# A change to a kernel

A Trainium2 kernel in Tile. Each change is traced through the code before it is run; then its result is given, and at the end why.

## The inputs

From the reference program:

~~~python
D_MODEL = 1024
BATCH = 1
SEQ = 2048
DEPTH = 2
ROPE_THETA = 10000.0
EPS = 1e-6
BLOCK = 128
FOX_HEADS = 8
FOX_DIM = D_MODEL // 16
GLA_HEADS = 4
GLA_DK = D_MODEL // 16
GLA_DV = D_MODEL // 8
GLA_RANK = 16
GLA_TAU = 16.0
GLA_CHUNK = 64
RET_HEADS = 4
RET_DK = D_MODEL // 16
RET_DV = D_MODEL // 8
RET_CHUNK = 128
DIL_HEADS = 8
DIL_DIM = D_MODEL // 16
DIL_PATTERNS = ((128, 1), (512, 4), (2048, 16))
FOX_W = FOX_HEADS * FOX_DIM
GLA_KW = GLA_HEADS * GLA_DK
GLA_VW = GLA_HEADS * GLA_DV
EVEN_MIX = FOX_W + GLA_VW
EVEN_SIZES = (FOX_W, FOX_W, FOX_W, FOX_HEADS, GLA_KW, GLA_KW, GLA_VW, GLA_RANK, EVEN_MIX)
EVEN_IN = sum(EVEN_SIZES)
RET_KW = RET_HEADS * RET_DK
RET_VW = RET_HEADS * RET_DV
DIL_W = DIL_HEADS * DIL_DIM
ODD_MIX = RET_VW + DIL_W
ODD_SIZES = (RET_KW, RET_KW, RET_VW, DIL_W, DIL_W, DIL_W, ODD_MIX)
ODD_IN = sum(ODD_SIZES)
kernel_name = "hybrid_fox_gla_retnet_dilated"
F32 = jnp.float32
_drawn_inputs = setup_inputs
def setup_inputs(seed: int = 0) -> dict:
    key = jax.random.key(seed)
    ks = jax.random.split(key, 16)
    NE = (DEPTH + 1) // 2
    NO = DEPTH // 2
    nrm = lambda k, shape: jax.random.normal(k, shape, F32)
    return {
        "x": nrm(ks[0], (BATCH, SEQ, D_MODEL)),
        "norm_even": 1.0 + 0.02 * nrm(ks[1], (NE, D_MODEL)),
        "w_in_even": nrm(ks[2], (NE, D_MODEL, EVEN_IN)) * D_MODEL ** -0.5,
        "b_f_even": 3.0 + 0.5 * nrm(ks[3], (NE, FOX_HEADS)),
        "w_lr_even": nrm(ks[4], (NE, GLA_RANK, GLA_KW)) * GLA_RANK ** -0.5,
        "b_lr_even": 0.02 * nrm(ks[5], (NE, GLA_KW)),
        "gla_norm_even": 1.0 + 0.02 * nrm(ks[6], (NE, GLA_VW)),
        "w_out_even": nrm(ks[7], (NE, EVEN_MIX, D_MODEL)) * EVEN_MIX ** -0.5,
        "norm_odd": 1.0 + 0.02 * nrm(ks[8], (NO, D_MODEL)),
        "w_in_odd": nrm(ks[9], (NO, D_MODEL, ODD_IN)) * D_MODEL ** -0.5,
        "ret_gn_w_odd": 1.0 + 0.02 * nrm(ks[10], (NO, RET_VW)),
        "ret_gn_b_odd": 0.02 * nrm(ks[11], (NO, RET_VW)),
        "w_out_odd": nrm(ks[12], (NO, ODD_MIX, D_MODEL)) * ODD_MIX ** -0.5,
        "final_norm": 1.0 + 0.02 * nrm(ks[13], (D_MODEL,)),
    }
def setup_inputs(seed=0):
    import zlib
    import numpy as np
    out = dict(_drawn_inputs(seed))
    spreads = {}
    factors = {'b_lr_even': 8.0,
     'gla_norm_even': 6.07,
     'norm_odd': 4.018,
     'ret_gn_w_odd': 7.624,
     'ret_gn_b_odd': 7.688,
     'final_norm': 2.743}
    for name, (base, spread) in spreads.items():
        noise = np.random.default_rng([zlib.crc32(name.encode()), seed]).standard_normal(out[name].shape)
        drawn = base * np.exp(spread * noise) if base else spread * noise
        out[name] = __import__('jax').numpy.asarray(drawn.astype(out[name].dtype))
    for name, factor in factors.items():
        out[name] = (out[name] * factor).astype(out[name].dtype)
    return out
~~~

## The kernel

This version passes the check below. Parts that the changes do not touch are left out, as marked.

~~~python
import math
from contextlib import ExitStack
import concourse.bass as bass
import concourse.tile as tile
from concourse import mybir
F32 = mybir.dt.float32
F16 = mybir.dt.float16
BF16 = mybir.dt.bfloat16
I32 = mybir.dt.int32
AF = mybir.ActivationFunctionType
OP = mybir.AluOpType
AX = mybir.AxisListType
PSUM = bass.MemoryType.PSUM
DRAM = bass.MemoryType.DRAM
S = 2048
D = 1024
NT = 16
KT = 8
EPS = 1e-6
BIG = float(2.0 ** 100)
LN_P = 10.0 * math.log(2.0)
U_BUFS = 2
GLA_BUFS = 2
RET_BUFS = 3
# ... lines 25 to 30 stand in the diff
    def __init__(self, ctx, tc, cst):
        self.tc, self.nc = tc, tc.nc
        nc = self.nc
        self.const = ctx.enter_context(tc.tile_pool(name="const", bufs=1))
        self.small = ctx.enter_context(tc.tile_pool(name="small", bufs=4))
        self.wpool = ctx.enter_context(tc.tile_pool(name="wpool", bufs=2))
        self.raws = [self.wpool]
        self.slots, self.slot = self.wpool.tile([128, 2, 2, KT, 256], F16, name="w256", bufs=1), 0
        self.queue = nc.sync
        self.dram = ctx.enter_context(tc.tile_pool(name="dram", bufs=1, space=DRAM))
        self.psum = ctx.enter_context(tc.tile_pool(name="psum", bufs=2, space=PSUM))
# ... lines 42 to 48 stand in the diff
        nc.vector.memset(self.half, 0.5)
    def ps(self, shape, tag, dt=F32):
        return self.psum.tile(shape, dt, name=tag, tag=tag)
    def pow2_scale(self, s, inv, ssq):
        nc = self.nc
        si, ii = s.bitcast(I32), inv.bitcast(I32)
        nc.vector.tensor_scalar(si, ssq.bitcast(I32), 24, 23,
                                op0=OP.logical_shift_right, op1=OP.logical_shift_left)
        nc.vector.tensor_scalar(ii, si, float(40 << 23), float(50 << 23), op0=OP.max, op1=OP.add)
        nc.vector.tensor_scalar(si, ii, -1.0, float(254 << 23), op0=OP.mult, op1=OP.add)
    def rstd(self, ssq, n, shift, k=1):
        nc = self.nc
        v = self.small.tile([128, 4], F32, name="rs_v")
        nc.vector.tensor_scalar(v[:, :k], ssq, 2.0 ** (-2 * shift) / n, EPS * 2.0 ** (-2 * shift),
                                op0=OP.mult, op1=OP.add)
        r = self.small.tile([128, 4], F32, name="rs_r")
        nc.gpsimd.tensor_tensor(r[:, :k], v[:, :k], self.mhalf[:, :k], op=OP.pow)
        return r
    def split(self, hi, lo, x, scale):
        self.nc.scalar.activation(hi, x, AF.Copy, scale=scale)
        self.nc.vector.scalar_tensor_tensor(lo, x, scale, hi, op0=OP.mult, op1=OP.subtract)
    def new_u(self):
        return {}
    def put_u(self, u, t, h, work):
# ... lines 73 to 89 stand in the diff
    def finish_w(self):
        if self.pending is not None:
            into, key, rest = self.pending
            self.pending = None
            into[key] = rest()
    def start_w(self, w, segs, gain, pool=None, space=None):
        nc = self.nc
        n = sum(c for _, c in segs)
        self.raws = self.raws[1:] + self.raws[:1]
        raw = self.raws[-1].tile([128, KT, 256], F32, name="w_raw", bufs=1)
        at = 0
        for c0, c in segs:
            self.queue.dma_start(raw[:, :, at:at + c],
                                 w[:, c0:c0 + c].rearrange("(k p) n -> p k n", p=128))
            at += c
        return lambda: self.split_w(raw, n, gain, pool, space)
    def split_w(self, raw, n, gain, pool, space):
        nc = self.nc
        am = self.small.tile([128, KT], F32, name="w_am")
        nc.vector.tensor_reduce(am, raw[:, :, :n], axis=AX.X, op=OP.max, apply_absolute_value=True)
        nc.vector.tensor_mul(am, am, gain)
        sq = self.small.tile([128, 1], F32, name="w_sq")
        nc.vector.scalar_tensor_tensor(am, am, 1.0, am, op0=OP.mult, op1=OP.mult, accum_out=sq)
        p = self.ps([128, 1], "aux")
        nc.tensor.matmul(p, self.ones, sq, start=True, stop=True)
        tot = self.small.tile([128, 1], F32, name="w_tot")
        nc.vector.tensor_copy(tot, p)
        s = self.small.tile([128, 1], F32, name="w_s")
        inv = self.small.tile([128, 1], F32, name="w_inv", bufs=8)
        self.pow2_scale(s, inv, tot)
        gs = self.small.tile([128, KT], F32, name="w_gs")
        nc.vector.tensor_scalar(gs, gain, s, None, op0=OP.mult)
        if pool is not None:
            space = pool.tile([128, 2, KT, n], F16, name=f"w{n}")
        elif space is None:
            space = self.slots[:, self.slot]
            self.slot = 1 - self.slot
        wh, wl = space[:, 0], space[:, 1]
        for k in range(KT):
            self.split(wh[:, k, :n], wl[:, k, :n], raw[:, k, :n], gs[:, k:k + 1])
        return wh, wl, inv
# ... lines 131 to 151 stand in the diff
    for c, unit in main:
        done += c
        while n < len(fill) and sent + fill[n][0] / 2 <= every * done / total:
            sent += fill[n][0]
            fill[n][1]()
            n += 1
        unit()
    for _, unit in fill[n:]:
        unit()
def take(units, cost):
    out = []
    while units and cost > 0:
        out.append(units.pop(0))
        cost -= out[-1][0]
    return out
class Extra:
    def __init__(self, co, u, w_in, gain, pool):
        self.co, self.u, self.w_in, self.gain, self.pools = co, u, w_in, gain, [pool]
        self.ks = co.const.tile([128, 4], F32, name="gate_k")
        self.chunks, self.w, self.next = [], {}, 0
# ... lines 172 to 175 left out
    def scaled(self, n, shift, name):
        k = self.co.small.tile([128, 1], F32, name=name)
        self.co.nc.vector.tensor_scalar(k, self.w[n][2], 2.0 ** shift, None, op0=OP.mult)
        return k
    def rows(self, n, t, k, store):
        co, nc = self.co, self.co.nc
        p = co.ps([128, 2, 256], "dn")
        for j in range(2):
            co.rows(p[:, j, :], self.u, t + j, self.w[n], 0, 256)
        x = self.pools[-1].tile([128, 2, 256], F32, name="x_out", bufs=2)
# ... lines 186 to 193 left out
        co, nc = self.co, self.co.nc
        p = co.ps([128, 512], "dn")
        co.cols(p, self.u, b, self.w[n], 128 * c, 128 * c + 128)
        x = self.pools[-1].tile([128, 512], F32, name="x_out", bufs=2)
        nc.scalar.activation(x, p, AF.Copy, scale=k)
        nc.gpsimd.dma_start(store[:, b * 512:(b + 1) * 512], x)
    def units(self, gate0, gate_d, after, rows=(), cols=()):
        co, nc = self.co, self.co.nc
        self.gate_at, ks, out = {}, {}, []
# ... lines 203 to 209 left out
        for first, store in rows:
# ... lines 211 to 213 left out
        for firsts, stores, shifts in cols:
            chunk([(f, 128) for f in firsts],
                  [(5.2, lambda n, b=b, c=c, st=stores: self.cols(n, b, c, ks[n][c], st[c])) for b in range(4) for c in range(2)],
                  lambda n, shifts=shifts: ks.__setitem__(n, [self.scaled(n, sh, f"x_k{c}") for c, sh in enumerate(shifts)]))
        for c in range(4):
            def start(n, c=c):
                self.gate_at[n] = c
                nc.vector.tensor_scalar(self.ks[:, c:c + 1], self.w[n][2], 2.0 ** -11, None, op0=OP.mult)
# ... lines 222 to 226 left out
class Recurrent:
    def __init__(self, pool, step, bufs):
        self.pool, self.step, self.bufs, self.rows, self.next = pool, step, bufs, {}, 0
    def advance(self):
        t = self.next
        self.rows[t] = self.pool.tile([128, 512], F32, name="o_rec", bufs=self.bufs)
        self.step(t, self.rows[t])
        self.next += 1
def mix_out(co, work, inputs, h_d, gate_d, gate_k, kept_d, first, ws, recur, finish, lag):
    nc = co.nc
    ld, ys = {}, {}
    def load(t):
        rows = slice(t * 128, (t + 1) * 128)
        y = inputs.tile([128, D], F32, name="o_gate", bufs=3 if first else 2)
        nc.sync.dma_start(y, gate_d[rows, :])
        m = inputs.tile([128, 512], F32, name="o_mix")
        nc.sync.dma_start(m, kept_d[rows, :])
        ld[t] = (y, m)
    def prep(t):
        y, m = ld.pop(t)
        h = work.tile([128, D], F32, name="o_h", bufs=lag + 1)
        nc.sync.dma_start(h, h_d[t * 128:(t + 1) * 128, :])
        halves = (m, recur.rows.pop(t)) if first == 0 else (recur.rows.pop(t), m)
        for c in range(4):
# ... lines 251 to 269 stand in the diff
        for half, (w, order, winv) in enumerate(ws):
            p = co.ps([128, 2, 256], "dn")
            for k in range(KT):
                nc.tensor.matmul(p, yh[:, k, :], w[:, :, 0, k, :], start=k == 0, stop=False)
                nc.tensor.matmul(p, yh[:, k, :], w[:, :, 1, k, :], start=False, stop=False)
                nc.tensor.matmul(p, yl[:, k, :], w[:, :, 0, k, :], start=False, stop=k == KT - 1)
            for i in range(2):
                c = 2 * half + i
                cs = slice(256 * c, 256 * c + 256)
                nc.vector.tensor_mul(sc[:, c:c + 1], inv, winv[i])
                nc.vector.scalar_tensor_tensor(h[:, cs], p[:, order[i], :], sc[:, c:c + 1], h[:, cs],
                                               op0=OP.mult, op1=OP.add)
        finish(t, h, work)
    load(0)
    for t in range(NT + lag):
        if t < NT:
            while recur.next < min(NT, t + 2):
                recur.advance()
            if t + 1 < NT:
                load(t + 1)
            prep(t)
            while recur.next < min(NT, t + recur.bufs):
                recur.advance()
        if t >= lag:
# ... lines 294 to 307 stand in the diff
    def tiles(self, h, t):
        co, nc, NJ = self.co, self.co.nc, self.NJ
        if t == 0:
            co.finish_w()
            self.st[h], self.v[h] = self.space(h)
            f = co.small.tile([128, 4], F32, name="hd_f")
            inv = self.w[h][2]
            nc.vector.tensor_scalar(f[:, 0:1], inv, inv, 2.0 ** 7, op0=OP.mult, op1=OP.mult)
            nc.vector.reciprocal(f[:, 1:2], f[:, 0:1])
            nc.vector.tensor_scalar(f[:, 2:3], inv, 32.0, None, op0=OP.mult)
            self.f[h] = f
        j = t % NJ
        if j == 0:
            self.x[h] = self.xpool.tile([128, 3, NJ, 128], F16, name="qk_x")
        x, v = self.x[h], self.v[h]
        js, ts = slice(j, j + 2), slice(t, t + 2)
        p = co.ps([128, 2, 3, 64], "dn")
        for i in range(2):
            co.rows(p[:, i].rearrange("p a d -> p (a d)"), self.u, t + i, self.w[h], 0, 192)
        src, scale = p[:, :, 0:2, :], 2.0 ** -15
        if self.rope is not None:
            src = self.rope(t, src)
        nc.scalar.activation(x[:, 0:2, js, 0:64], src.rearrange("p j s d -> p s j d"), AF.Copy, scale=scale)
        nc.scalar.activation(v[:, ts, 0:64], p[:, :, 2, :], AF.Copy, scale=2.0 ** -15)
        for s, dst in ((0, x[:, 0, js, 64:128]), (1, x[:, 2, js, 0:64])):
            nc.vector.scalar_tensor_tensor(dst, src[:, :, s, :], scale, x[:, s, js, 0:64],
                                           op0=OP.mult, op1=OP.subtract)
        nc.vector.scalar_tensor_tensor(v[:, ts, 64:128], p[:, :, 2, :], 2.0 ** -15, v[:, ts, 0:64],
                                       op0=OP.mult, op1=OP.subtract)
# ... lines 337 to 343 stand in the diff
    def units(self, h):
        return [(4.0, lambda t=t: self.tiles(h, t)) for t in range(0, NT, 2)]
def periods(heads, attend, extra, first, share, rest, ready):
    H = 8
    per = (sum(c for c, _ in extra) + 32.0 * (H - first) - share) / (H - 1)
    for h in range(H - 1):
        fill = heads.units(h + 1) if h + 1 >= first else []
        more = take(extra, per - sum(c for c, _ in fill))
        both = []
        a, b = len(fill), len(more)
        for n in range(a + b):
            x = more if a * (len(both) - (a - len(fill))) < b * (a - len(fill)) and more or not fill else fill
            both.append(x.pop(0))
        if first <= h + 2 < H:
            both.insert(len(both) // 2, (0.0, lambda: heads.load(h + 2)))
            both.insert(len(both) // 2 + 2, (0.0, heads.co.finish_w))
        merge(attend(h), both)
    left = []
    while rest > 0:
        left.insert(0, extra.pop())
        rest -= left[0][0]
    merge(attend(H - 1, ready), extra)
    return left
def lagged(steps, lag):
    out, wait = [], []
    for c1, a, c2, b in steps:
        out.append((c1, a))
        wait.append((c2, b))
        if len(wait) > lag:
            out.append(wait.pop(0))
    return out, wait
def fox(co, work, heads, cum_d, mix_d, causal):
    nc = co.nc
    identb = work.tile([128, 128], BF16, name="identb", bufs=1)
    nc.vector.tensor_copy(identb, co.ident)
    maskb = work.tile([128, 128], BF16, name="maskb", bufs=1)
    nc.vector.tensor_sub(maskb, co.ident, causal)
    nc.vector.tensor_scalar(maskb, maskb, BIG, None, op0=OP.mult)
    cbs, live, outs = {}, {}, {}
    def decay(h):
        cbs[h] = []
        for c in range(2):
            x = work.tile([128, 1024], F32, name="cb", bufs=3)
            src = cum_d.rearrange("(t h) i -> h t i", h=8)[h:h + 1, c * 8:(c + 1) * 8, :]
# ... lines 388 to 467 stand in the diff
def log_sigmoids(co, xs, tmps):
    nc = co.nc
    for x, t in zip(xs, tmps):
        nc.scalar.activation(t, x, AF.Abs)
    for t in tmps:
        nc.scalar.activation(t, t, AF.Tanh, scale=0.5)
    for x, t in zip(xs, tmps):
        nc.scalar.activation(t, t, AF.Ln, scale=0.5, bias=co.half)
        nc.vector.scalar_tensor_tensor(x, x, 0.0, t, op0=OP.min, op1=OP.add)
class Gates:
    def __init__(self, co, work, w_lr, b_f, b_lr, cst):
        self.co, self.work = co, work
        nc = co.nc
        self.bf = self.table(work, [128, 8], "gl_bf", b_f.to_broadcast([128, 8]))
        self.wlr = self.table(work, [16, 256], "gl_wlr", w_lr)
        self.blr = self.table(work, [128, 2], "gl_blr", b_lr.rearrange("o (a p) -> p (o a)", p=128))
        self.cst = cst
        self.ff = work.tile([128, NT, 8], F32, name="gl_ff")
        self.g = [work.tile([128, S], F32, name=f"gl_g{pr}") for pr in range(2)]
# ... lines 487 to 490 left out
    def block(self, b, u, w):
        co, nc = self.co, self.co.nc
        p = co.ps([128, 4, 24], "aux")
        for j in range(4):
            co.rows(p[:, j, :], u, 4 * b + j, w, 0, 24)
        k10 = co.small.tile([128, 1], F32, name="gl_k10")
        nc.vector.tensor_scalar(k10, w[2], 2.0 ** -10, None, op0=OP.mult)
        fg = self.work.tile([128, 4, 24], F32, name="gl_fg", bufs=2)
        nc.scalar.activation(fg, p, AF.Copy, scale=k10)
        nc.vector.tensor_add(self.ff[:, 4 * b:4 * b + 4, :], fg[:, :, 0:8],
                             self.bf[:, None, :].to_broadcast([128, 4, 8]))
        pt = co.ps([16, 512], "big")
# ... lines 503 to 507 left out
            pg = co.ps([128, 512], "big")
# ... lines 509 to 511 left out
        co, nc, ff = self.co, self.co.nc, self.ff
# ... lines 513 to 517 left out
        pc = co.ps([128, 128], "big")
# ... lines 519 to 521 left out
        po = co.ps([128, 1], "big")
# ... lines 523 to 541 left out
def gla(co, work, glq_d, glv_d, tables, gm):
    nc = co.nc
    states, raw, ready = [], {}, {}
# ... lines 545 to 552 left out
        raw[t] = v
# ... lines 554 to 574 left out
    def step(t, out):
        if 0 < t < NT - 1:
            load(t + 1)
        for pr in range(2):
            qt, kt, ek, v = ready.pop((t, pr))
            if t + 1 < NT:
                pkd = co.ps([128, 128], "aux")
# ... lines 582 to 584 left out
            pa = co.ps([128, 2, 512], "big")[:, :, 0:128]
            for x in range(2):
                xs = slice(64 * x, 64 * x + 64)
                nc.tensor.matmul(pa[:, x, :], kt[xs, :], qt[xs, :], start=True, stop=True)
            at = work.tile([128, 2, 128], F32, name="gl_at", bufs=1)
            nc.vector.tensor_mul(at, pa, gm[:, None, :].to_broadcast([128, 2, 128]))
            po = co.ps([128, 2, 512], "big")[:, :, 0:128]
            for x in range(2):
                xs = slice(64 * x, 64 * x + 64)
# ... lines 594 to 596 left out
            if t + 1 < NT:
                pu = co.ps([128, 128], "aux")
                for x in range(2):
                    xs = slice(64 * x, 64 * x + 64)
# ... lines 601 to 611 left out
            ssq = co.small.tile([128, 2], F32, name="gl_ssq")
# ... lines 613 to 629 left out
def retention(co, work, qkv_d, gn_w, gn_b, cst, rp):
# ... lines 631 to 646 left out
    first = work.tile([128, 2, 128], F32, name="rt_state")
# ... lines 648 to 656 left out
        pt = co.ps([128, 4, 128], "aux")
# ... lines 658 to 665 left out
        pa = co.ps([128, 2, 512], "big").rearrange("p x (b n) -> p x b n", n=128)[:, :, 0:2, :]
# ... lines 667 to 672 left out
        po = co.ps([128, 2, 512], "big")
        po = [po[:, h % 2, 128 * (h // 2):128 * (h // 2) + 128] for h in range(4)]
        pu = co.ps([128, 2, 128], "aux")
# ... lines 676 to 700 left out
def dilated(co, work, keep, heads, cst, v_d, rec_d, mix_d):
# ... lines 702 to 704 left out
    recs, live = {}, {}
# ... lines 706 to 725 left out
    def scores(h, g, pat, units):
        rec, st, f = recs[h][pat], heads.st[h], heads.f[h]
        p = co.ps([128, 1024], "big")
        raw = work.tile([128, 1024], F32, name="dl_s")
        ph = work.tile([128, 1024], F16, name="dl_ph")
        pl = work.tile([128, 1024], F16, name="dl_pl")
        pt = work.tile([128, 2, 8, 128], F16, name="dl_pt")
        m = co.small.tile([128, 4], F32, name="dl_m")
        at, spans = 0, []
        for n, qs, ks, vs in units:
            width = 128 * len(vs)
            sp = slice(at, at + width)
            spans.append(sp)
            at += width
            nc.tensor.matmul(p[:, sp], st[:, 0, qs], st[:, 1, ks], start=True, stop=False)
            nc.tensor.matmul(p[:, sp], st[:, 0, qs], st[:, 2, ks], start=False, stop=True)
        for i, ((n, _, _, vs), sp) in enumerate(zip(units, spans)):
            nc.vector.tensor_tensor_reduce(
                out=raw[:, sp], in0=p[:, sp], in1=mask[:, 256 - 128 * len(vs):], scale=f[:, 0:1],
                scalar=-3.0e38, op0=OP.add, op1=OP.max, accum_out=rec[:, n, 64:65])
            nc.vector.tensor_scalar(m[:, i:i + 1], rec[:, n, 64:65], -1.0, LN_P, op0=OP.mult, op1=OP.add)
            nc.scalar.activation(raw[:, sp], raw[:, sp], AF.Exp, bias=m[:, i:i + 1],
                                 accum_out=rec[:, n, 65:66])
        nc.scalar.activation(ph[:, :at], raw[:, :at], AF.Copy)
        nc.vector.tensor_sub(pl[:, :at], raw[:, :at], ph[:, :at])
        nc.sync.dma_start_transpose(pt[:, 0, :at // 128, :], ph[:, :at])
        nc.sync.dma_start_transpose(pt[:, 1, :at // 128, :], pl[:, :at])
        live[h, g] = (pt, spans)
    def values(h, g, pat, units):
        pt, spans = live.pop((h, g))
        rec = recs[h][pat]
        pv = co.ps([128, 4, 128], "aux")
        for i, ((n, _, _, vs), sp) in enumerate(zip(units, spans)):
            for k, x in enumerate(vs):
                kt = sp.start // 128 + k
                nc.tensor.matmul(pv[:, i, :], pt[:, 0, kt, :], x, start=k == 0, stop=False)
                nc.tensor.matmul(pv[:, i, 0:64], pt[:, 1, kt, :], x[:, 0:64], start=False,
                                 stop=k == len(vs) - 1)
        o1 = work.tile([128, 4, 64], F32, name="dl_o1", bufs=1)
        nc.scalar.activation(o1, pv[:, :, 0:64], AF.Copy)
        ns = [un[0] for un in units]
        if ns == sorted(ns):
            nc.vector.tensor_add(rec[:, ns[0]:ns[0] + 4, 0:64], pv[:, :, 64:128], o1)
        else:
            nc.vector.tensor_add(rec[:, 1:4, 0:64], pv[:, 0:3, 64:128], o1[:, 0:3, :])
            nc.vector.tensor_add(rec[:, 0:1, 0:64], pv[:, 3:4, 64:128], o1[:, 3:4, :])
        if pat and g % 4 == 3:
            rd = rec_d[h, pat - 1]
            lay = ("(b i r) n -> i b r n", "(i b r) n -> i b r n")[pat - 1]
            nc.gpsimd.dma_start(rd.rearrange(lay, b=4, r=4), rec.rearrange("p (b r) n -> p b r n", r=4))
            nc.gpsimd.dma_start(rec, rd.rearrange("(t p) n -> p t n", p=128))
# ... lines 777 to 801 left out
    late = []
    def attend(h, ready=None):
        gs = groups(h)
        order = [4, 5, 6, 7, 8, 9, 10, 11, 0, 1, 2, 3]
        steps = [(0.9, lambda g=g: scores(h, g, *gs[g]), 0.7, lambda g=g: values(h, g, *gs[g])) for g in order]
        units, wait = lagged(steps, LAG)
# ... lines 808 to 812 left out
        late[:] = wait + [(0.0, lambda: mixed(h))]
# ... lines 814 to 817 left out
def decoder(tc, cst, x, norm_even, w_in_even, b_f_even, w_lr_even, b_lr_even, gla_norm_even, w_out_even,
            norm_odd, w_in_odd, ret_gn_w_odd, ret_gn_b_odd, w_out_odd, final_norm, out):
    nc = tc.nc
    with ExitStack() as ctx:
        co = Core(ctx, tc, cst)
        gate_d = co.dram.tile([2, S, D], F32, name="gate_d")
        mix_d = co.dram.tile([2, S, D], F32, name="mix_d")
        h_d = co.dram.tile([S, D], F32, name="h_d")
        cum_d = co.dram.tile([128, 128], F32, name="cum_d")
        v_d = co.dram.tile([8, S, 128], F16, name="v_d")
        glq_d = co.dram.tile([2, 128, 3, S], F32, name="glq_d")
        glv_d = co.dram.tile([S, 512], F32, name="glv_d")
        qkv_d = co.dram.tile([S, 1024], F32, name="qkv_d")
        rec_d = co.dram.tile([8, 2, S, 66], F32, name="rec_d")
        x = x[0]
        g_even, g_odd, go_even, go_odd = (co.const.tile([128, KT], F32, name=n)
                                          for n in ("g_even", "g_odd", "go_even", "go_odd"))
        nc.vector.memset(go_even[:, 0:4], 1.0)
        nc.vector.memset(go_odd, 1.0)
        def opened(name, bufs=1, side="left"):
            pool = tc.tile_pool(name=name, bufs=bufs, side=side, reuse_waits="tile")
            return pool, pool.__enter__()
        def close(*pools):
            for pool, _ in pools:
                pool.__exit__(None, None, None)
        def last_columns(heads, w_out, gain, into):
            halves = []
            def begin(c):
                if not halves:
                    x = heads.pools[0].tile([128, 4, S], F16, name="head", bufs=1)
                    halves.append(x.rearrange("p (c a) (k n) -> p c a k n", c=2, k=KT))
                    into["space"] = halves[0]
                co.begin_w(into, c, w_out, [(512 + 256 * c, 256)], gain, None, halves[0][:, c])
            return [lambda: begin(0), co.finish_w, lambda: begin(1), co.finish_w]
        def out_weights(extra, last):
            first = [extra.w[extra.next - 2], extra.w[extra.next - 1]]
            order = (co.slot, 1 - co.slot)
            return [(co.slots, order, [w[2] for w in first]), (last["space"], (0, 1), [last[c][2] for c in range(2)])]
        even = opened("even", 1, "right")
        us = opened("u", 4, "right")
        co.upool = us[1]
        w_last = [{}, {}]
# ... lines 860 to 866 stand in the diff
                            [((1544 + 128 * p, 1800 + 128 * p), (glq_d[p][:, 0], glq_d[p][:, 1]), (-13, -10))
                             for p in range(2)])
        tables = [(co.const.tile([128, 3, NT], F32, name=f"gl_offs{pr}"),
                   co.const.tile([128, NT - 1], F32, name=f"gl_dec{pr}")) for pr in range(2)]
        gmask = co.const.tile([128, 128], F32, name="gl_mask")
        with tc.tile_pool(name="gg", bufs=1, reuse_waits="tile") as gg:
            with tc.tile_pool(name="in", bufs=2, reuse_waits="tile") as work:
                co.raws = [co.wpool, work]
                xs, ws = {}, {}
                def load(t):
                    xs[t] = work.tile([128, D], F32, name="x_h", bufs=3)
                    nc.sync.dma_start(xs[t], x[t * 128:(t + 1) * 128, :])
                load(0)
                heads.load(0)
                nc.sync.dma_start(g_even, norm_even[0].rearrange("(k p) -> p k", p=128))
                load(1)
                load(2)
                co.put_u(u, 0, xs.pop(0), work)
                co.begin_w(ws, 0, w_in, [(1536, 8), (2568, 16)], g_even)
# ... lines 886 to 888 left out
                for t in range(1, NT):
                    if t + 2 < NT:
                        load(t + 2)
                    co.put_u(u, t, xs.pop(t), work)
                    if t == 1:
                        heads.load(1)
                    if t == 2:
                        extra.load()
# ... lines 897 to 900 left out
                    if t == 8:
                        nc.sync.dma_start(gmask, cst["c_tri"])
                        nc.sync.dma_start(g_odd, norm_odd[0].rearrange("(k p) -> p k", p=128))
                        nc.sync.dma_start(go_even[:, 4:8], gla_norm_even[0].rearrange("(k p) -> p k", p=128))
                co.raws = [co.wpool]
            with tc.tile_pool(name="gt", bufs=1, reuse_waits="tile") as work:
                gates.finish(work, cum_d, glq_d, tables)
            for t in range(0, NT, 2):
                heads.tiles(0, t)
            extra.load()
# ... lines 911 to 916 stand in the diff
        with tc.tile_pool(name="fx", bufs=2, reuse_waits="tile") as work:
            left = periods(heads, fox(co, work, heads, cum_d, mix_d[0], gmask), units, 1, SHARE1, REST1,
                           last_columns(heads, w_out, go_even, w_last[0]) + [start_gla]
                           + [lambda: recur[1].advance()] * GLA_BUFS)
            for _, unit in left:
                unit()
            co.finish_w()
        close(odd)
        u2 = co.new_u()
        def to_odd(t, h1, work):
            nc.gpsimd.dma_start(h_d[t * 128:(t + 1) * 128, :], h1)
            co.put_u(u2, t, h1, work)
        tab, pre = opened("tab"), opened("pre", 2)
        rp = tab[1].tile([128, NT, 96], F32, name="rope")
        nc.sync.dma_start(rp, cst["c_rope"])
        def rope(t, q):
            tabs = (rp[:, t:t + 2, None, a:a + 32].to_broadcast([128, 2, n, 32])
# ... lines 934 to 940 stand in the diff
            heads.load(0)
            heads.load(1)
            co.finish_w()
        close(recur[0])
        w_in, w_out = w_in_odd[0], w_out_odd[0]
        odd = opened("odd", 2)
        pools.append(odd[1])
        with (tc.tile_pool(name="dl", bufs=2, reuse_waits="tile") as work,
              tc.tile_pool(name="dk", bufs=2, reuse_waits="tile") as keep):
            extra = Extra(co, u2, w_in, g_odd, pre[1])
            units = extra.units(2560, gate_d[1], [(w_out, [(256 * c, 256)], go_odd) for c in range(2)],
                                [(256 * c, qkv_d[:, 256 * c:256 * c + 256]) for c in range(4)])
            extra.load()
            extra.load()
            for _, unit in heads.units(0):
                unit()
            left = periods(heads, dilated(co, work, keep, heads, cst, v_d, rec_d, mix_d[1][:, 512:1024]), units, 1,
                           SHARE2, REST2, last_columns(heads, w_out, go_odd, w_last[1]))
        close(odd)
        rt = opened("rt", 2)
        recur = Recurrent(rt[1], retention(co, rt[1], qkv_d, ret_gn_w_odd, ret_gn_b_odd, cst, rp), RET_BUFS)
        merge([(1.0, recur.advance)] * RET_ROWS, left)
# ... lines 963 to 965 left out
        def to_out(t, h2, work):
            if not fn:
                fn.append(work.tile([128, D], F32, name="fn", bufs=1))
                nc.sync.dma_start(fn[0], final_norm[None, :].to_broadcast([128, D]))
            junk = work.tile([128, D], BF16, name="junk", bufs=1)
            ssq = co.small.tile([128, 1], F32, name="ssq")
            nc.scalar.activation(junk, h2, AF.Square, accum_out=ssq)
            r = co.rstd(ssq, D, 0)
            nc.vector.scalar_tensor_tensor(h2, h2, r[:, 0:1], fn[0], op0=OP.mult, op1=OP.mult)
            nc.sync.dma_start(out[0, t * 128:(t + 1) * 128, :], h2)
        with (tc.tile_pool(name="mi", bufs=2, reuse_waits="tile") as inputs,
              tc.tile_pool(name="mo", bufs=2, side="right", reuse_waits="tile") as work):
# ... lines 978 to 980 left out
def constants():
# ... lines 982 to 993 left out
    inv = np.power(10000.0, -np.arange(0, 64, 2) / 64.0).astype(np.float32)
    ang = (np.arange(S, dtype=np.float32)[:, None] * inv[None, :]).astype(np.float64)
    cos, sin = np.cos(ang), np.sin(ang)
    rope = np.concatenate([cos, -sin, sin], axis=1)
# ... lines 998 to 1009 left out
def kernel(**inputs):
# ... lines 1011 to 1015 left out
    for name in _INS:
        a = np.ascontiguousarray(inputs[name])
        arrays[f"in_{name}_dram"] = a
        args.append(nc.dram_tensor(f"in_{name}_dram", a.shape, mybir.dt.from_np(a.dtype), kind="ExternalInput").ap())
    for name, a in constants().items():
        arrays[f"{name}_dram"] = a
        cst[name] = nc.dram_tensor(f"{name}_dram", a.shape, F32, kind="ExternalInput").ap()
# ... lines 1023 to 1027 left out
~~~

## The check

Each version is built for the chip and then run in the instruction-level simulator with its race detector on. The run must end, and the outputs must be finite and agree with the reference within bounds. A version can fail by a data race, a semaphore race, a deadlock, NaN or inf, wrong values, a read of memory that it has not written, or a refusal by the build. The simulator fills memory that was never written with NaN and refuses most reads of bytes that still belong to an earlier tile. Tile gives a tile its slot at its first write; tiles of one tag take their slots in the order in which the code first writes them, while other ready work may be reordered; a deadlock over slots is found when the kernel is built. The race detector takes semaphore waits and drains, with what follows from them, as order. Queue order serves between TensorE's matmuls and transposes, except in the row-tile case below; on another engine it does not order a compute instruction's write after an earlier compute instruction's read, whatever the distance. It also counts as data races, when nothing orders them, two engines on one PSUM bank and 32-partition quadrant, reads included; two matmuls from different row tiles of one tiling mode into one bank and quadrant; and two Pool instructions in which different Q7 cores both read or both write the same 16 partitions, the cores being counted from each operand's start partition. A wait on an engine's compute instruction covers its earlier compute instructions. Most reads of SBUF or PSUM bytes last written under another tensor's name are refused, padding included.

## Change 1, to the kernel above

~~~diff
--- before.py
+++ after.py
@@ -25,6 +25,7 @@
 RET_ROWS = 3
 SHARE1, REST1 = 120.0, 20.0
 SHARE2, REST2 = 80.0, 40.0
+W = 17 * 128
 LAG = 2
 LAG_EVEN, LAG_ODD = 2, 2
 class Core:
@@ -42,7 +43,7 @@
         self.ident = self.const.tile([128, 128], F32, name="ident")
         self.ones = self.const.tile([128, 128], F32, name="ones")
         nc.vector.memset(self.ones, 1.0)
-        self.pending = None
+        self.pending, self.last = None, None
         self.mhalf = self.const.tile([128, 4], F32, name="mhalf")
         nc.vector.memset(self.mhalf, -0.5)
         self.half = self.const.tile([128, 1], F32, name="half")
@@ -73,17 +74,14 @@
         nc = self.nc
         b, j = divmod(t, 4)
         if j == 0:
-            u[b] = (self.upool.tile([128, KT, 512], F16, name="uh"),
-                    self.upool.tile([128, KT, 512], F16, name="ul"))
-        junk = work.tile([128, D], BF16, name="junk", bufs=1)
+            u[b] = self.upool.tile([128, 2, KT, 512], F16, name="ut")
+        x = work.tile([128, 2, D], F16, name="u_x", bufs=U_BUFS)
         ssq = self.small.tile([128, 1], F32, name="ssq")
-        nc.scalar.activation(junk, h, AF.Square, accum_out=ssq)
-        hi = work.tile([128, D], F16, name="u_hi", bufs=U_BUFS)
-        lo = work.tile([128, D], F16, name="u_lo", bufs=U_BUFS)
+        nc.scalar.activation(x[:, 1].bitcast(BF16), h, AF.Square, accum_out=ssq)
         r = self.rstd(ssq, D, 10)
-        self.split(hi, lo, h, r[:, 0:1])
-        for part, x in zip(u[b], (hi, lo)):
-            nc.sync.dma_start_transpose(part[:, :, j * 128:(j + 1) * 128], x)
+        self.split(x[:, 0], x[:, 1], h, r[:, 0:1])
+        nc.sync.dma_start_transpose(u[b].rearrange("p s k n -> p (s k) n")[:, :, j * 128:(j + 1) * 128],
+                                    x.rearrange("p s n -> p (s n)"))
     def begin_w(self, into, key, *args):
         self.finish_w()
         self.pending = into, key, self.start_w(*args)
@@ -131,21 +129,21 @@
     def rows(self, out, u, t, w, c0, c1):
         nc = self.nc
         b, j = divmod(t, 4)
-        uh, ul = u[b]
+        uh, ul = u[b][:, 0], u[b][:, 1]
         wh, wl = w[0], w[1]
         for k in range(KT):
             xs = slice(j * 128, (j + 1) * 128)
             nc.tensor.matmul(out, uh[:, k, xs], wh[:, k, c0:c1], start=k == 0, stop=False)
             nc.tensor.matmul(out, uh[:, k, xs], wl[:, k, c0:c1], start=False, stop=False)
-            nc.tensor.matmul(out, ul[:, k, xs], wh[:, k, c0:c1], start=False, stop=k == KT - 1)
+            self.last = nc.tensor.matmul(out, ul[:, k, xs], wh[:, k, c0:c1], start=False, stop=k == KT - 1)
     def cols(self, out, u, b, w, c0, c1):
         nc = self.nc
-        uh, ul = u[b]
+        uh, ul = u[b][:, 0], u[b][:, 1]
         wh, wl = w[0], w[1]
         for k in range(KT):
             nc.tensor.matmul(out, wh[:, k, c0:c1], uh[:, k, :], start=k == 0, stop=False)
             nc.tensor.matmul(out, wh[:, k, c0:c1], ul[:, k, :], start=False, stop=False)
-            nc.tensor.matmul(out, wl[:, k, c0:c1], uh[:, k, :], start=False, stop=k == KT - 1)
+            self.last = nc.tensor.matmul(out, wl[:, k, c0:c1], uh[:, k, :], start=False, stop=k == KT - 1)
 def merge(main, fill):
     total, every = sum(c for c, _ in main) or 1.0, sum(c for c, _ in fill)
     done, sent, n = 0.0, 0.0, 0
@@ -251,19 +249,17 @@
             cs = slice(256 * c, 256 * c + 256)
             nc.vector.scalar_tensor_tensor(y[:, cs], halves[c // 2][:, 256 * (c % 2):256 * (c % 2) + 256],
                                            gate_k[:, c:c + 1], y[:, cs], op0=OP.mult, op1=OP.mult)
-        hi = inputs.tile([128, D], F16, name="u_hi", bufs=U_BUFS)
-        lo = inputs.tile([128, D], F16, name="u_lo", bufs=U_BUFS)
+        x = inputs.tile([128, 2, D], F16, name="u_x", bufs=U_BUFS)
+        hi, lo = x[:, 0], x[:, 1]
         ssq = co.small.tile([128, 1], F32, name="ssq")
         nc.scalar.activation(lo.bitcast(BF16), y, AF.Square, accum_out=ssq)
         s = co.small.tile([128, 1], F32, name="y_s")
         inv = co.small.tile([128, 1], F32, name="y_inv")
         co.pow2_scale(s, inv, ssq)
         co.split(hi, lo, y, s)
-        yh = work.tile([128, KT, 128], F16, name="yh", bufs=lag + 1)
-        yl = work.tile([128, KT, 128], F16, name="yl", bufs=lag + 1)
-        nc.sync.dma_start_transpose(yh, hi)
-        nc.sync.dma_start_transpose(yl, lo)
-        ys[t] = (yh, yl, inv, h)
+        yt = work.tile([128, 2, KT, 128], F16, name="yt", bufs=lag + 1)
+        nc.sync.dma_start_transpose(yt.rearrange("p s k n -> p (s k) n"), x.rearrange("p s n -> p (s n)"))
+        ys[t] = (yt[:, 0], yt[:, 1], inv, h)
     def products(t):
         yh, yl, inv, h = ys.pop(t)
         sc = co.small.tile([128, 4], F32, name="y_sc")
@@ -294,14 +290,18 @@
             products(t - lag)
 class Heads:
     NJ = 4
-    def __init__(self, co, pools, xpool, wpool, u, w_in, col0, gain, rope=None):
+    def __init__(self, co, pools, xpool, wpool, u, w_in, col0, gain, chunked, rope=None):
         self.co, self.pools, self.xpool, self.wpool = co, pools, xpool, wpool
         self.u, self.w_in, self.col0, self.gain = u, w_in, col0, gain
-        self.rope = rope
+        self.rope, self.chunked = rope, chunked
         self.w, self.x, self.st, self.v, self.f = {}, {}, {}, {}, {}
+        self.wpool_closed = False
     def space(self, h):
         x = self.pools[h % 2].tile([128, 4, S], F16, name="head", bufs=1)
-        return x[:, 0:3, :], x[:, 3, :].rearrange("p (t n) -> p t n", n=128)
+        st = x[:, 0:3, :]
+        if self.chunked:
+            st = st.rearrange("p s n -> p (s n)").rearrange("p (c s n) -> p c s n", s=3, n=512)
+        return st, x[:, 3, :].rearrange("p (t n) -> p t n", n=128)
     def load(self, h):
         self.co.begin_w(self.w, h, self.w_in, [(self.col0 + 512 * s + 64 * h, 64) for s in range(3)], self.gain,
                         self.wpool)
@@ -337,7 +337,11 @@
         if j == NJ - 2:
             nc.vector.tensor_copy(x[:, 1, :, 64:128], x[:, 1, :, 0:64])
             nc.vector.tensor_copy(x[:, 2, :, 64:128], x[:, 2, :, 0:64])
-            for s in range(3):
+            if self.chunked:
+                nc.sync.dma_start_transpose(
+                    self.st[h][:, t // NJ].rearrange("p s n -> p (s n)").rearrange("p (a b) -> p a b", b=128),
+                    x.rearrange("p s a b -> p (s a b)"))
+            for s in range(0 if self.chunked else 3):
                 nc.sync.dma_start_transpose(
                     self.st[h][:, s, (t + 2 - NJ) * 128:(t + 2) * 128].rearrange("p (a b) -> p a b", b=128),
                     x[:, s].rearrange("p a b -> p (a b)"))
@@ -388,80 +392,90 @@
             nc.sync.dma_start(x.rearrange("p (t i) -> p t i", i=128), src.to_broadcast([128, 8, 128]))
             nc.gpsimd.tensor_scalar(x, x, heads.f[h][:, 1:2], None, op0=OP.mult)
             cbs[h].append(x)
-    def sized(dt, name, i):
-        if i < 8:
-            return work.tile([128, 1024], dt, name=name + "1", bufs=1)
-        return work.tile([128, S], dt, name=name + "2", bufs=1)
-    def scores(h, i):
+    def scores(h, n):
         st, f, cb = heads.st[h], heads.f[h], cbs[h]
-        n = 128 * (i + 1)
-        if h < 7 and i >= 8 and i % 2:
-            raw = heads.wpool.tile([128, S], F32, name="fx_s2", bufs=1)
+        pool = work if n % 2 == 0 or heads.wpool_closed else heads.wpool
+        raw = pool.tile([128, 2 * W], F16, name="fx_s", bufs=1)
+        x = raw.bitcast(F32)
+        m = co.small.tile([128, 4], F32, name="fx_m")
+        at, parts = 0, []
+        for part, i in enumerate((15 - n, n)):
+            width = 128 * (i + 1)
+            parts.append(slice(at, at + width))
+            q = st[:, i // 4, 0, (i % 4) * 128:(i % 4 + 1) * 128]
+            for c in range((width + 1023) // 1024):
+                p = co.ps([128, 1024], "big")
+                wide = min(1024, width - c * 1024)
+                for k0 in range(0, wide, 512):
+                    k1 = min(k0 + 512, wide)
+                    ks, kn = c * 2 + k0 // 512, k1 - k0
+                    last = c * 1024 + k1 == width
+                    nc.tensor.matmul(p[:, k0:k1], q, st[:, ks, 1, 0:kn], start=True, stop=False)
+                    nc.tensor.matmul(p[:, k0:k1], q, st[:, ks, 2, 0:kn], start=False, stop=not last)
+                    if last:
+                        nc.tensor.matmul(p[:, k1 - 128:k1], identb, maskb, start=False, stop=True)
+                col = part + 1 if c + 1 == (width + 1023) // 1024 else 0
+                nc.vector.tensor_tensor_reduce(
+                    out=x[:, at + c * 1024:at + c * 1024 + wide], in0=p[:, :wide], in1=cb[c][:, :wide],
+                    scale=f[:, 0:1], scalar=m[:, 0:1] if c else -3.0e38, op0=OP.add, op1=OP.max,
+                    accum_out=m[:, col:col + 1])
+            at += width
+        nm = co.small.tile([128, 8], F32, name="fx_nm", bufs=6)
+        nc.vector.tensor_scalar(nm[:, 0:2], m[:, 1:3], -1.0, LN_P, op0=OP.mult, op1=OP.add)
+        for part, sp in enumerate(parts):
+            nc.scalar.activation(x[:, sp], x[:, sp], AF.Exp, bias=nm[:, part:part + 1],
+                                 accum_out=nm[:, 2 + part:3 + part])
+        ph = work.tile([128, W], F16, name="fx_ph")
+        pl = raw[:, 0:W]
+        nc.scalar.activation(ph, x[:, 0:W], AF.Copy)
+        nc.vector.tensor_sub(pl, x[:, 0:W], ph)
+        th = work.tile([128, W // 128, 128], F16, name="fx_th")
+        tl = work.tile([128, W // 128, 128], F16, name="fx_tl")
+        nc.sync.dma_start_transpose(th, ph)
+        nc.sync.dma_start_transpose(tl, pl)
+        live[h, n] = (th, tl, nm)
+    def values(h, n):
+        th, tl, nm = live.pop((h, n))
+        v = heads.v[h]
+        pv = co.ps([128, 2, 128], "aux")
+        at = 0
+        for part, i in enumerate((15 - n, n)):
+            for k in range(i + 1):
+                nc.tensor.matmul(pv[:, part, :], th[:, at, :], v[:, k, :], start=k == 0, stop=False)
+                nc.tensor.matmul(pv[:, part, 0:64], tl[:, at, :], v[:, k, 0:64], start=False, stop=k == i)
+                at += 1
+        nc.vector.reciprocal(nm[:, 4:6], nm[:, 2:4])
+        nc.vector.tensor_scalar(nm[:, 6:8], nm[:, 4:6], heads.f[h][:, 2:3], None, op0=OP.mult)
+        o2 = work.tile([128, 2, 128], F32, name="fx_o2")
+        nc.vector.tensor_mul(o2, pv, nm[:, 6:8, None].to_broadcast([128, 2, 128]))
+        for part, i in enumerate((15 - n, n)):
+            g = i // 4
+            if (h, g) not in outs:
+                outs[h, g] = [work.tile([128, 4, 64], F32, name="fx_o", bufs=3), 0]
+            o = outs[h, g]
+            nc.gpsimd.tensor_add(o[0][:, i % 4, :], o2[:, part, 0:64], o2[:, part, 64:128])
+            o[1] += 1
+            if o[1] == 4:
+                nc.gpsimd.dma_start(
+                    mix_d[g * 512:(g + 1) * 512, h * 64:(h + 1) * 64].rearrange("(j p) n -> p j n", p=128), o[0])
+    def behind(h, n):
+        if co.last is None:
+            values(h, n)
         else:
-            raw = sized(F32, "fx_s", i)
-        m = co.small.tile([128, 4], F32, name="fx_m")
-        q = st[:, 0, i * 128:(i + 1) * 128]
-        for c in range((n + 1023) // 1024):
-            p = co.ps([128, 1024], "big")
-            width = min(1024, n - c * 1024)
-            for k0 in range(0, width, 512):
-                k1 = min(k0 + 512, width)
-                ks = slice(c * 1024 + k0, c * 1024 + k1)
-                last = c * 1024 + k1 == n
-                nc.tensor.matmul(p[:, k0:k1], q, st[:, 1, ks], start=True, stop=False)
-                nc.tensor.matmul(p[:, k0:k1], q, st[:, 2, ks], start=False, stop=not last)
-                if last:
-                    nc.tensor.matmul(p[:, k1 - 128:k1], identb, maskb, start=False, stop=True)
-            nc.vector.tensor_tensor_reduce(
-                out=raw[:, c * 1024:c * 1024 + width], in0=p[:, :width], in1=cb[c][:, :width],
-                scale=f[:, 0:1], scalar=m[:, c - 1:c] if c else -3.0e38, op0=OP.add, op1=OP.max,
-                accum_out=m[:, c:c + 1])
-        nm = co.small.tile([128, 4], F32, name="fx_nm", bufs=6)
-        nc.vector.tensor_scalar(nm[:, 0:1], m[:, c:c + 1], -1.0, LN_P, op0=OP.mult, op1=OP.add)
-        nc.scalar.activation(raw[:, :n], raw[:, :n], AF.Exp, bias=nm[:, 0:1], accum_out=nm[:, 1:2])
-        ph = sized(F16, "fx_ph", i)
-        pl = sized(F16, "fx_pl", i)
-        nc.scalar.activation(ph[:, :n], raw[:, :n], AF.Copy)
-        nc.vector.tensor_sub(pl[:, :n], raw[:, :n], ph[:, :n])
-        th = sized(F16, "fx_th", i).rearrange("p (a b) -> p a b", b=128)
-        tl = sized(F16, "fx_tl", i).rearrange("p (a b) -> p a b", b=128)
-        nc.sync.dma_start_transpose(th[:, :i + 1, :], ph[:, :n])
-        nc.sync.dma_start_transpose(tl[:, :i + 1, :], pl[:, :n])
-        live[h, i] = (th, tl, nm)
-    def values(h, i):
-        th, tl, nm = live.pop((h, i))
-        v = heads.v[h]
-        pv = co.ps([128, 128], "aux")
-        for k in range(i + 1):
-            nc.tensor.matmul(pv, th[:, k, :], v[:, k, :], start=k == 0, stop=False)
-            nc.tensor.matmul(pv[:, 0:64], tl[:, k, :], v[:, k, 0:64], start=False, stop=k == i)
-        nc.vector.reciprocal(nm[:, 2:3], nm[:, 1:2])
-        nc.vector.tensor_mul(nm[:, 3:4], nm[:, 2:3], heads.f[h][:, 2:3])
-        o1 = work.tile([128, 64], F32, name="fx_o1")
-        nc.scalar.activation(o1, pv[:, 0:64], AF.Copy, scale=nm[:, 3:4])
-        g = i // 4
-        if (h, g) not in outs:
-            outs[h, g] = [work.tile([128, 4, 64], F32, name="fx_o", bufs=3), 0]
-        o = outs[h, g]
-        nc.vector.scalar_tensor_tensor(o[0][:, i % 4, :], pv[:, 64:128], nm[:, 3:4], o1,
-                                       op0=OP.mult, op1=OP.add)
-        o[1] += 1
-        if o[1] == 4:
-            nc.gpsimd.dma_start(
-                mix_d[g * 512:(g + 1) * 512, h * 64:(h + 1) * 64].rearrange("(j p) n -> p j n", p=128), o[0])
+            with co.tc.issue_after(co.last.ins):
+                values(h, n)
     late = []
     def attend(h, ready=None):
         decay(h)
-        steps = [(0.11 * (i + 1), lambda i=i: scores(h, i), 0.086 * (i + 1), lambda i=i: values(h, i))
-                 for i in (12, 0, 13, 1, 14, 2, 15, 3, 8, 4, 9, 5, 10, 6, 11, 7)]
+        steps = [(1.9, lambda n=n: scores(h, n), 1.5, lambda n=n: behind(h, n)) for n in range(8)]
         units, wait = lagged(steps, LAG)
         for n, x in enumerate(late):
             units.insert(2 * n + 1, x)
-        behind = 2 * len(late) + 1
+        behind_late = 2 * len(late) + 1
         late[:] = wait
         if ready:
             for i, x in enumerate(ready):
-                units.insert(behind + 5 * i, (0.0, x))
+                units.insert(behind_late + 2 * i, (0.0, x))
             units += late
         return units
     return attend
@@ -860,7 +874,7 @@
         u = co.new_u()
         w_in, w_out = w_in_even[0], w_out_even[0]
         wq, odd = opened("wq", 2, "right"), opened("odd", 2)
-        heads = Heads(co, (even[1], odd[1]), odd[1], wq[1], u, w_in, 0, g_even)
+        heads = Heads(co, (even[1], odd[1]), odd[1], wq[1], u, w_in, 0, g_even, True)
         extra = Extra(co, u, w_in, g_even, odd[1])
         units = extra.units(2584, gate_d[0], [(w_out, [(256 * c, 256)], go_even) for c in range(2)],
                             [(2056 + 256 * p, glv_d[:, 256 * p:256 * p + 256]) for p in range(2)],
@@ -911,6 +925,7 @@
         recur = []
         def start_gla():
             close(wq)
+            heads.wpool_closed = True
             recur.append(opened("gl", 2, "right"))
             pool = recur[0][1]
             recur.append(Recurrent(pool, gla(co, pool, glq_d, glv_d, tables, gmask), GLA_BUFS))
@@ -934,7 +949,7 @@
                     for a, n in ((0, 4), (32, 2), (64, 2)))
             return rotate(co, pre[1], q, *tabs, "dl_r")
         pools = [even[1]]
-        heads = Heads(co, pools, pre[1], pre[1], u2, w_in_odd[0], 1024, g_odd, rope)
+        heads = Heads(co, pools, pre[1], pre[1], u2, w_in_odd[0], 1024, g_odd, False, rope)
         with tc.tile_pool(name="mo", bufs=2, reuse_waits="tile") as work:
             ws = out_weights(extra, w_last[0])
             mix_out(co, work, work, x, gate_d[0], extra.ks, mix_d[0][:, 0:512], 0, ws, recur[1], to_odd, LAG_EVEN)
~~~

### Trace

1. Hunks, in the diff's order.
 - `W = 17 * 128`, and `self.last` in Core.
 - `put_u`: one tile `ut` [128, 2, KT, 512] replaces `uh`/`ul`. One `u_x` replaces `junk`, `u_hi`, `u_lo`. One transpose replaces two.
 - `rows`/`cols`: slice `u[b]` and record the last matmul in `co.last`.
 - `mix_out`: `u_x` and `yt`, one transpose.
 - Heads: `chunked`, `wpool_closed`, and st viewed as [c, s, n].
 - `tiles`: one 12-block transpose when chunked.
 - `fox`: query blocks 15-n and n share tiles `fx_s`, `fx_ph`, `fx_th`, `fx_tl`. `values` runs under `issue_after(co.last.ins)`.
 - `decoder`: True and False for `chunked`, and the `wpool_closed` flag.

2. `put_u` layout. Source column s*1024 + k*128 + c lands in block s*8+k. The destination view `p (s k) n` has stride 512 over both s and k, so it merges to 16 blocks. For t=0, t=5 and t=15 the pair (b, j) is (0,0), (1,1), (3,3), and columns j*128 to j*128+128 are filled for both s. The Square writes `x[:, 1]` first, then `split` overwrites both halves before the transpose. All of this goes through one tile, so Tile orders it. `ut` with 4 slots is 16 KiB each, the bytes of the old pair. It closes.

3. `mix_out`. `yt` has the same block order, and `yt[:, 0]` and `yt[:, 1]` serve as yh and yl. In the first call `inputs` and `work` are one pool, so the tag `u_x` is shared by `prep(t)` and `put_u(t-2)`. Each tile is freed by its own transpose, and `put_u(t-2)` needs only older `yt` tiles. No cycle arises there.

4. Chunked st. `x` [128, 3, 4, 128] flattens to 1536 columns, 12 blocks ordered (s, a). The destination `st[:, t // 4]` is [3, 512], ordered the same. The trips are t=2, 6, 10, 14, giving chunks 0 to 3. Readers use `st[:, i // 4, 0, (i % 4) * 128...]` and `st[:, c*2 + k0//512, 1, 0:kn]`. For i=15, c=1, k0=512 the chunk is 3 and kn=512. Correct.

5. `scores` widths. n=0 gives 2048+128=2176=W; n=3 gives 1664+512; n=7 gives 1152+1024. Part 0 always has two chunks: c=0 writes m[0], and c=1 seeds from m[0] and writes m[1]. Part 1 has one chunk and writes m[2]. `nm[:, 0:2]` reads m[1:3]. Every column is written before it is read. Each 512-column group has its own bank, and the mask matmul closes the last.

6. Overlay: `pl = raw[:, 0:W]` is written by `tensor_sub` while `x` in the same bytes is read. Output element i sits at byte 2i and the input at 4i, so an ascending pass is safe. The Trainium skill gives `tensor_tensor` no 2-port mode, and the fp32 input rules out 2x_1P. `ph` is finished first because it is an operand. This closes.

7. `values`: `pv` [128, 2, 128] is 1 KiB in one bank. Part 1's start clears the bits of part 0 only after part 0 has finished, so its data stays. `o2` is read by Pool from SBUF, which is legal. Space in fx: the old tags were 12+6+6+6+6 KiB plus `fx_o1` 512 B, 37376. The new ones are 8704×4 plus `fx_o2` 2048, 36864. `wq` gains 512, and `fx_nm` 96 before padding. It nets near zero.

8. `issue_after`. Could `values` be queued behind a matmul that itself waits for those values? In `attend(h)`, the units run s0, late(h-1, 6), s1, late(h-1, 7), s2, v0 and so on. The late values read `heads.v[h-1]`. The fill contains `tiles(h+1, t)`, whose head tile comes from `pools[h % 2].tile(..., bufs=1)`, the slot that head h-1 holds. So the write `v[:, ts, 0:64]` of tiles(h+1, 0) waits for late 7, and until then its `dn` PSUM tile stays held. `dn` has two slots.

9. Before the change, late 7 could go ahead of any stalled projection matmul on TensorE. Now it must follow `co.last`. If `tiles(h+1, 0)` and `tiles(h+1, 2)` hold both `dn` slots and a further projection has been traced, `co.last` waits for a `dn` slot, that slot waits for the head slot, and the head slot waits for late 7. That is a cycle.

10. What is traced before late 7? The main total is 8·1.9+8·1.5=27.2, and 6.8 is done, a quarter. The cols chunks cost 8·5.2 each; the costs of rows and gate chunks are left out. Their column count per unit equals that of cols (48·256 = 24·512), so 5.2 is a fair estimate. Then extra is about 333, `per` about 62.4, six extras are taken, `every` is about 63.2, and the threshold before late 7 is 15.8.

11. Interleaving starts T0, X, T2, X. After T0, X, T2, `sent` is 13.2. X evacuates freely, so T2 can use X's slot, and late 7 behind T2 is satisfiable. The next X needs 13.2+2.6=15.8 against 15.8, a tie. If a period's extras begin with a zero-cost unit, the order is T0, 0, T2, X, T4. Then `sent` is 8 at X (10.6) and 13.2 at T4 (15.2), so both are traced before late 7, and the cycle of step 9 closes. `take` leaves a trailing zero-cost unit to start the next period, and six units per period over eight-unit chunks brings a chunk boundary to h=4. Whether such units exist stands in left-out lines, so this is likely but not certain.

12. Remaining places. `wpool_closed` is set before any later odd `scores` of head 7 asks for a tile. `fx_th` has two slots with three pairs in flight; the third transpose only waits for earlier values, which do not need it. These close.

13. Weighing: layouts, sums, banks and space all close. The one open place is the TensorE order edge against the two `dn` slots and the single head slot per parity. The traced counts sit at or over the edge, so the forecast is a slot deadlock found at the build, with real doubt because of the unseen costs.

Verdict before the run: it deadlocks (chance of passing: 46 in 100).

### Result

The version deadlocked.

~~~text
DeadlockException: Deadlock detected!
Tile w_raw_5119 (needed by I-5120, InstDMACopy from kernel.py::100) is waiting for a slot of tag 'w_raw' (without tag= or offset=, a tile's tag is its name) of pool 'wpool' (bufs=1); all of that tag's slots are held by w_raw_4986.
Tile cb_5606 (needed by I-5607, InstDMACopy from kernel.py::392) is waiting for a slot of tag 'cb' (without tag= or offset=, a tile's tag is its name) of pool 'fx' (bufs=3); all of that tag's slots are held by cb_4220, cb_4223, cb_5603.
Tile head_4226 (needed by I-4282, InstActivation from kernel.py::331) is waiting for a slot of tag 'head' (without tag= or offset=, a tile's tag is its name) of pool 'odd' (bufs=1); all of that tag's slots are held by head_1487.
Tile dn_4498 (needed by I-4499, InstMatmult from kernel.py::136) is waiting for a slot of tag 'dn' (without tag= or offset=, a tile's tag is its name) of pool 'psum' (bufs=2); all of that tag's slots are held by dn_4232, dn_4410.
Tile fx_th_4494 (needed by I-4496, InstDmaTransposeAnt from kernel.py::434) is waiting for a slot of tag 'fx_th' (without tag= or offset=, a tile's tag is its name) of pool 'fx' (bufs=2); all of that tag's slots are held by fx_th_4123, fx_th_4313.
Tile fx_tl_4495 (needed by I-4497, InstDmaTransposeAnt from kernel.py::435) is waiting for a slot of tag 'fx_tl' (without tag= or offset=, a tile's tag is its name) of pool 'fx' (bufs=2); all of that tag's slots are held by fx_tl_4124, fx_tl_4314.
Tile fx_s_4774 (needed by I-4781, InstCustomDveAnt from kernel.py::418) is waiting for a slot of tag 'fx_s' (without tag= or offset=, a tile's tag is its name) of pool 'wq' (bufs=1); all of that tag's slots are held by fx_s_4467.
Tile big_4789 (needed by I-4790, InstMatmult from kernel.py::413) is waiting for a slot of tag 'big' (without tag= or offset=, a tile's tag is its name) of pool 'psum' (bufs=2); all of that tag's slots are held by big_4776, big_4782.
[cut]
~~~

## Trying a fix

Step 9 found it. dn_4498 (line 136) is the later projection, waiting behind dn_4232 and dn_4410; head_4226 (line 331) waits for head_1487. fx_th_4123, still held, likely belongs to late 7, the reader that would free that head. The message is cut.

~~~diff
--- before.py
+++ after.py
@@ -473,5 +473,5 @@
             units.insert(2 * n + 1, x)
         behind_late = 2 * len(late) + 1
-        late[:] = wait
+        late[:] = [(c, lambda n=n: values(h, n)) for n, (c, _) in enumerate(wait, 8 - LAG)]
         if ready:
             for i, x in enumerate(ready):
~~~

The two carried-over units, n = 6 and 7, lose the edge to `co.last`, so they can free the old head while projections wait for `dn`. The six others keep it: they read `heads.v[h]`, whose slot no projection traced before them awaits. Slots and bytes stay the same. The risk is a second fault that the deadlock hid, in the overlay, the closing of `wq` or the left-out lines; it looks smaller than the cure. Chance of passing: 80 in 100.

The patched version passed the check.

The run confirms that dropping the edge from the two carried-over units clears the deadlock, and that no second fault hides from the check; the patched version was not run on a chip. The patch cures the fault without added order. It gives up the queueing of two of each head's eight units, head 7's included, where no later head tile of this loop waits. The other six keep the edge.

## Why change 1 failed

The deciding rule is the NoSync edge that `issue_after` adds, taken with the slot counts in the code: a reader that must free a slot may not be ordered behind work that waits for that slot.

On a chip. The build stops while the instructions are being ordered, so no program exists and nothing reaches a chip.

The trace in hindsight. Steps 8 and 9 decided it, and the cycle they name is the one reported.

Step 11 is false where its zero-cost unit "brings a chunk boundary to h=4" as the place of failure: the ids give attention on head 2. The gap from `head_1487` to `head_4226` is 2739, about two periods of 1383 (`cb_4220` to `cb_5603`). If `head_1487` were head 3, head 1's tile, some 2740 ids earlier, would have a negative id.

Step 11's printed order T0, X, T2 fits the ids: between `fx_th_4313` and `dn_4410` there is room for one 48-matmul projection and one `values`. A further projection, `dn_4498`, followed before late 7; it was an extra, since `tiles(3, 4)` would take a `qk_x` tile just before its `dn` tile, and id 4497 is already the second transpose of `scores(2, 1)`. So the ring closed without the order T0, 0, T2, X, T4.

Steps 10 and 11 rested on left-out costs, and the zero-cost units were a guess.

To carry over. When a change orders a consumer behind an earlier-traced instruction, follow the slots which that instruction needs, and check that none of them stays held by work that waits, directly or through other slots, for the slot that the consumer must free.
